# A change to a kernel

A Trainium2 kernel in raw Bass. Each change is traced through the code before it is run; then its result is given, and at the end why.

## The inputs

From the reference program:

~~~python
D_MODEL = 1024
BATCH = 1
SEQ = 256
DEPTH = 1
D_MIX = D_MODEL
RWKV_WIDTH = D_MIX // 2
RWKV_HEAD_DIM = 64
RWKV_HEADS = RWKV_WIDTH // RWKV_HEAD_DIM
DECAY_LORA = 64
ICLR_LORA = 64
GATE_LORA = 128
GLA_V_WIDTH = D_MIX - RWKV_WIDTH
GLA_HEADS = 4
GLA_DV = GLA_V_WIDTH // GLA_HEADS
GLA_DK = GLA_DV // 2
GLA_K_WIDTH = GLA_HEADS * GLA_DK
GLA_GATE_LORA = 16
GLA_TAU = 16.0
GLA_CHUNK = 16
N_GROUPS = 4
EXPERTS_PER_GROUP = 8
N_EXPERTS = N_GROUPS * EXPERTS_PER_GROUP
TOP_K = 2
D_EXPERT = 512
MOE_BLOCK = 128
RMS_EPS = 1e-6
RWKV_GN_EPS = 64e-5
RWKV_SPLITS = (RWKV_WIDTH, RWKV_WIDTH, RWKV_WIDTH, DECAY_LORA, DECAY_LORA, ICLR_LORA, ICLR_LORA, GATE_LORA)
GLA_SPLITS = (GLA_K_WIDTH, GLA_K_WIDTH, GLA_V_WIDTH, GLA_GATE_LORA, GLA_GATE_LORA, GLA_V_WIDTH)
RWKV_COLS = sum(RWKV_SPLITS)
D_IN_PROJ = RWKV_COLS + sum(GLA_SPLITS)
DEPTH_2 = 2
N_EVEN = (DEPTH_2 + 1) // 2
N_ODD = DEPTH_2 // 2
Q_BLOCK = 128
EPS = 1e-6
SB_HEADS = 8
SB_HEAD_DIM = 64
MLA_HEADS = 8
def setup_inputs(seed=0):
    out = dict(first_inputs(seed))
    for name, value in second_inputs(seed + 1).items():
        if name != "x":
            out[name + "_2"] = value
    return out
def setup_inputs(seed=0):
    import zlib
    import numpy as np
    out = dict(_drawn_inputs(seed))
    spreads = {}
    factors = {'rw_ln_b': 4.122,
     'moe_b_coarse': 3.5,
     'moe_b_fine': 3.016,
     'att_q_latent_norm_2': 5.425,
     'att_kv_latent_norm_2': 3.754,
     'att_q_norm_2': 3.385,
     'att_k_norm_2': 4.162,
     'ssm_norm_2': 42.958,
     'ssm_a_re_2': 200.0,
     'dffn_norm_2': 5.68,
     'moe_norm_2': 4.348,
     'ssm_a_im_2': 2.9,
     'ssm_log_dt_2': 2.913,
     'ssm_b_re_2': 2.863,
     'ssm_b_im_2': 3.255,
     'ssm_c_re_2': 2.995,
     'ssm_c_im_2': 2.827}
    for name, (base, spread) in spreads.items():
        noise = np.random.default_rng([zlib.crc32(name.encode()), seed]).standard_normal(out[name].shape)
        drawn = base * np.exp(spread * noise) if base else spread * noise
        out[name] = jnp.asarray(drawn.astype(out[name].dtype))
    for name, factor in factors.items():
        out[name] = (out[name] * factor).astype(out[name].dtype)
    return out
~~~

## The kernel

This version passes the check below. Parts that the changes do not touch are left out, as marked.

~~~python
from contextlib import ExitStack
import numpy as np
import concourse.bass as bass
from concourse import mybir
F32 = mybir.dt.float32
ALU = mybir.AluOpType
ACT = mybir.ActivationFunctionType
AXX = mybir.AxisListType.X
P = 128
T = 256
TT = T // P
D = 1024
KT = D // P
# ... lines 14 to 34 left out
MR, MN, MQK = 32, 64, 96
N_E1, F1 = 32, 512
N_E2, F2 = 8, 3584
FC = 512
NFC = F2 // FC
CAP = P
HALF = CAP // 2
QUART = CAP // 4
THIRDS = 3 * QUART
# ... lines 44 to 49 stand in the diff
                  ("ln2", 8), ("att", 8), ("qlat", 2), ("kvlat", 1), ("dffn", 8), ("ssm", 8), ("moe", 8),
                  ("sd", 4), ("lre", 16), ("lim", 16), ("ldt", 16)):
    PAR[_name] = (_n, _c)
# ... lines 53 to 61 left out
def constants():
# ... lines 63 to 66 left out
    up = same & (r <= c)
# ... lines 68 to 87 left out
    half = MR // 2
# ... lines 89 to 102 left out
        self.banks, self.filled, self.emptied = banks, filled, emptied
        self.at, n = {}, 0
        for name, count in stages:
# ... lines 106 to 110 left out
    def claim(self, pe, n):
        if n >= len(self.banks):
            pe.wait_ge(self.emptied, n - len(self.banks) + 1)
        return self.bank(n)
    def claim_two(self, pe, n, after=-1):
        pe.wait_ge(self.emptied, max(n - len(self.banks) + 2, after + 1))
        return self.bank(n), self.bank(n + 1)
    def take(self, eng, n):
        eng.wait_ge(self.filled, n + 1)
        return self.bank(n)
    def landed(self, eng, n):
        eng.wait_ge(self.emptied, n + 1)
# ... lines 123 to 129 left out
    def settle(self):
        if self.n:
            self.eng.wait_ge(self.sem, self.n)
def block_kernel(nc, a, out):
    ctx = ExitStack()
    with ctx:
# ... lines 136 to 145 left out
        st = sb("st", [P, 96])
        wr = sb("wr", [P, KT, 48])
        slot = [sb(f"slot{i}", [P, KT, FC]) for i in range(3)]
        def pcol(name, i=0, n=1):
            o = PAR[name][0] + i
            return par[:, o:o + n]
# ... lines 152 to 154 left out
        def cst(name, i=0, n=None):
            o, m = C0[name]
            n = m if n is None else n
            return con[:, o + i * n:o + i * n + n]
# ... lines 159 to 165 left out
        psum = [low[:, i, :] for i in range(4)] + [high[:, i, :] for i in range(4)]
# ... lines 167 to 198 left out
        S = sb("S", [P, NCH, 4, HD], stack=rw)
# ... lines 200 to 268 left out
        spare = sb("dense_part", [P, 10, T], stack=ssm)
# ... lines 270 to 288 left out
        xgh = sb("xgh", [P, 2, KT, HALF], stack=packed8)
# ... lines 290 to 292 left out
        rank_o = sb("rank_o", [P, TT, N_E2], stack=packed8)
        wexp_o = sb("wexp_o", [P, TT, N_E2], stack=packed8)
        cnt8 = sb("cnt8", [P, 4, N_E2], stack=packed8)
        hot = sb("hot", [P, 2, N_E2, N_E2], stack=packed8)
        lineup = sb("lineup", [P, N_E2], mybir.dt.uint32, stack=packed8)
# ... lines 298 to 306 left out
        msk = sb("msk", [P, TT, N_E1], stack=ffn)
        rank = sb("rank", [P, TT, N_E1], stack=ffn)
        cnt = sb("cnt", [P, 3], stack=ffn)
# ... lines 310 to 312 left out
        xgT = sb("xgT", [P, 2, KT, CAP], stack=ffn)
# ... lines 314 to 337 left out
        slot_in = [sem(f"slot_in{i}") for i in range(8)]
        v_filled, v_emptied = sem("v_filled"), sem("v_emptied")
        s_filled, s_emptied = sem("s_filled"), sem("s_emptied")
# ... lines 341 to 392 left out
        gu_read = sem("gu_read")
        down_read = sem("down_read")
        gate_read = sem("gate_read")
# ... lines 396 to 409 left out
        V = Ring(psum[0:4], v_filled, v_emptied, [
            ("ln1", 4), ("gl_z", 2)]
            + [(f"gl{d}_{n}", 2) for d in range(DIRS) for n in ("q", "h")] + [(f"gl{d}_{n}", 2) for n in ("own", "y") for d in range(DIRS)]
            + [("kk", 2)]
            + [(f"rw{d}_{n}", c) for d in range(DIRS) for n, c in (("l", 8), ("inv", inv_len), ("g", 2), ("r", 2), ("o", 2), ("s", 1), ("ya", 2), ("s1", 1), ("y", 2))]
            + [("mixT", 2), ("ln2", 3), ("route1", 1), ("ln2c", 1), ("route1b", 1), ("rank1", 1), ("count1", 1),
# ... lines 416 to 426 left out
        S_ = Ring(psum[4:8], s_filled, s_emptied, [
            ("gl_g", 1), ("gl_qk", 2), ("gl_v", 2), ("gl0_kt", 1), ("gl1_kt", 1), ("gl_og", 2),
            ("rw_k", 3), ("rw0_lora", 4), ("rw_rest", 5), ("rw0_tr", 6), ("vt", 2), ("rw0_T2", 1), ("rw1_lora", 2), ("rw0_T2b", 1), ("rw1_lora_a", 2)]
            + [(f"rw0_{n}", c) for n, c in SOLVE_S]
            + [(f"rw1_{n}", c) for n, c in (("tr", 6), ("gate", 2), ("mixg", 2), ("bonus", 1), ("T2", 1), ("T2b", 1)) + SOLVE_S]
            + [("lat", 2)] + [(f"sqk{j}", 1) for j in SQK] + [("headsT", 8), ("sv0", 1), ("turned0", 2), ("turned1", 2), ("sv1", 1)]
# ... lines 433 to 478 left out
        loads, uses = {}, [0] * 6
# ... lines 480 to 487 left out
        uses = [u + N_E1 // 2 - (i in (3, 4)) for i, u in enumerate(uses)]
# ... lines 489 to 494 left out
        ffn_use = list(uses)
        for u in range(NFC):
            for j in range(3):
# ... lines 498 to 504 stand in the diff
            def __init__(self):
                self.filled, self.emptied = sem("mixed_filled"), sem("mixed_emptied")
                self.gate_filled, self.silu = sem("mixed_gate_filled"), sem("mixed_silu")
                self.sel_ready, self.up_copied = sem("mixed_sel_ready"), sem("mixed_up_copied")
                self.up_sum, self.y_half = sem("mixed_up_sum"), sem("mixed_y_half")
# ... lines 510 to 521 stand in the diff
                stages = []
                for k in self.gathers(-1):
                    stages.append((("x", k), self.banks_of(k)))
                for n in range(UNITS + 1):
# ... lines 526 to 534 left out
            def wide(self, k):
                return k < WIDE
            def banks_of(self, k):
                return 2 if self.wide(k) else 1
# ... lines 539 to 542 left out
            def gathers(self, n):
                return [k for k in self.chosen if max(self.first(k) - 2, -1) == n]
            def turns(self, n):
                return [k for k in range(N_E2) if self.at[k, 2] == n]
# ... lines 547 to 553 stand in the diff
                return max(i for i in range(n) if self.wide(self.seq[i][0]))
        mix2 = Mixed()
        class Quads:
# ... lines 557 to 587 left out
        def either(eng, x, inline, dense, packed, gathered=None):
# ... lines 589 to 596 left out
            eng.wait_ge(route_known, 1 if x is moe1 else 2)
# ... lines 598 to 608 left out
        def arrived(eng, name):
            i, n = loads[name]
            eng.wait_ge(slot_in[i], 16 * n)
# ... lines 612 to 619 left out
        def _(sp):
            def load(name, src, ring=None, item=None):
                if isinstance(ring, Ring):
                    sp.wait_ge(ring.filled, item + 1)
                elif ring is not None:
                    sp.wait_ge(ring, item)
# ... lines 626 to 649 left out
            def flat_slot(i):
                return slot[i][:].rearrange("p a b -> p (a b)")
            g1, u1, d1 = a["moe_w_gate"], a["moe_w_up"], a["moe_w_down"]
            def weight(e, j, src):
                i = weight_slot(e, j)
                sp.dma_start(flat_slot(i), src[e]).then_inc(slot_in[i], 16)
            sp.dma_start(wr[:, :, 0:36], a["wr1"].rearrange("(t p) n -> p t n", p=P)).then_inc(router_in, 16)
            sp.dma_start(wr[:, :, 36:44], a["moe_router_2"][0].rearrange("(t p) n -> p t n", p=P)).then_inc(router_in, 16)
            sp.wait_ge(v_filled, V.at["rw0_y"] + 2)
            weight(1, 2, d1)
            sp.wait_ge(s_filled, S_.at["rw1_h"] + 2)
            weight(0, 1, u1)
            sp.wait_ge(v_filled, V.at["rw1_o"] + 2)
            weight(1, 0, g1)
            weight(1, 1, u1)
            sp.wait_ge(v_filled, V.at["rw1_y"] + 2)
# ... lines 666 to 672 left out
            for e in range(2, N_E1):
                if e < N_E1 - 1:
                    sp.wait_ge(gate_read, e - 1)
                    weight(e, 0, g1)
                    sp.wait_ge(gu_read, e - 1)
                    weight(e, 1, u1)
                sp.wait_ge(down_read, e - 1)
# ... lines 680 to 690 left out
            def whole(name, src, ready=None, value=None):
# ... lines 692 to 694 left out
                sp.dma_start(flat_slot(i), src).then_inc(slot_in[i], 16)
# ... lines 696 to 698 left out
            sp.wait_ge(v_filled, V.at["wout2b"] + 1)
# ... lines 700 to 705 left out
            for u in range(1, NFC):
                if u + 1 < NFC:
                    whole(f"f{u + 1}_0", fg[u + 1], gu_read, N_E1 + u)
                    whole(f"f{u + 1}_1", fu[u + 1])
                else:
                    load("s0", a["ssm_w_in_2"][0], gu_read, N_E1 + u)
                    whole("s1", a["ssm_w_glu_2"][0])
# ... lines 713 to 745 stand in the diff
                sp.wait_ge(out_ready, j + 1)
                sp.dma_start(parts[:, t, c, :], x_sb[:, t, c * 512:c * 512 + 512]).then_inc(out_done, 16)
            sp.wait_ge(out_done, 64)
        @block.tensor
        def _(pe):
            def mm(o, l, r, start=True, stop=True):
                return nc.tensor.matmul(o, l, r, start=start, stop=stop)
            def keep_busy(b, n):
                for _ in range(n):
                    mm(b[:, 0:T], ident, cst("causal"))
# ... lines 756 to 890 left out
            def lora(d, i):
                lo = 64 * d
                wt, src = ((w2, 12), (a2, 13))[i]
# ... lines 894 to 914 left out
            half = [slice(64 * c, 64 * c + 64) for c in range(2)]
# ... lines 916 to 1105 left out
            def states(d, between):
# ... lines 1107 to 1115 left out
                def carried(two, chunks):
                    for k in range(4):
                        for e in range(2):
                            for g in chunks:
                                t, c = g // 2, g % 2
                                src = Hc[:, order[0]] if g == order[1] else S[:, g]
# ... lines 1122 to 1177 left out
            def out_proj(names, item, norm, late=None):
                for t in range(TT):
                    for c, name in enumerate(names):
                        if (t, c) == (1, 1):
                            turn(norm, 0)
                        project(V.claim(pe, out_item(item, 2 * t + c))[:, :], arrived(pe, name), t, 0, 512,
# ... lines 1184 to 1203 stand in the diff
                        if norm and (t, c) == (1, 1):
                            turn(norm, 0)
                        pe.wait_ge(se, sn + 2 * t + c - 3)
                        b = S_.bank(sp_ + 2 * t + c)
                        for f in range(4):
                            last = mm(b[:, :], hact[:, parity, f, t * P:t * P + P],
# ... lines 1210 to 1217 stand in the diff
                        b = psum[2 * t + j]
                        for q in range(4):
                            c = (4 * j + q) * P
                            last = nc.tensor.transpose(b[:, q * P:q * P + P], xn[:, t, c:c + P], ident)
# ... lines 1222 to 1237 stand in the diff
                    pe.wait_ge(slot_in[j], 16 * arrived_)
                    for q in range(KT):
                        last = mm(psum[bank % 4][:, :], xgT[:, b, q, :], slot[j][:, q, :], q == 0, q == KT - 1)
# ... lines 1241 to 1258 left out
                def down_proj(n, c, parity, arrived_, before):
                    j = 3 * parity + 2
                    w = slot[j][:].rearrange("p a b -> p (a b)").rearrange("p (t n) -> p t n", t=4)
                    pe.wait_ge(slot_in[j], 16 * arrived_)
# ... lines 1263 to 1271 left out
                    if c < x.nfc - 1:
                        last.then_inc(down_read, 1)
# ... lines 1274 to 1280 left out
                def loaded(i, k, c, j):
# ... lines 1282 to 1333 left out
                i = x.count // 2 - 1
                down_proj(n, x.nfc - 1, (x.nfc + x.nfc - 1) % 2, loaded(i, 1, x.nfc - 1, 2), x.count - 1)
                scatter(x.count - 1)
# ... lines 1337 to 1344 stand in the diff
                    b = m.lane(k) % 2
                    if part == 0 and c == 0:
                        ring.landed(pe, ring.at["x", k] + m.banks_of(k) - 1)
# ... lines 1348 to 1359 left out
                    if ROOM[k] == THIRDS and part == 0:
                        gate, up = weights(n, 0), weights(n, 1)
                        for q in range(KT):
                            for i in range(4):
                                c_ = slice(QUART * min(i, 2), QUART * min(i, 2) + QUART)
                                last = mm(psum[7][QUART * i:QUART * i + QUART, :], xgT[:, b, q, c_],
                                          (up if i == 3 else gate)[:, q, :], q == 0, q == KT - 1)
# ... lines 1367 to 1373 stand in the diff
                                          up[:, q + KT // 2 * i, :], q == 0, q == KT // 2 - 1)
                        last.then_inc(ring.filled, 1)
                        return
                    if part == 0:
                        o = ring.claim(pe, ring.at["hid", n])
                        weights(n, 0)
# ... lines 1380 to 1389 stand in the diff
                def turn_hidden(n):
                    ring.landed(pe, ring.at["hid", n])
# ... lines 1392 to 1396 left out
                def down_proj(n):
# ... lines 1398 to 1400 left out
                    lane = m.lane(k)
                    if m.wide(k) and c == 0 and lane:
                        pe.wait_ge(m.y_emptied, 2 * lane)
# ... lines 1404 to 1425 left out
                    else:
                        if c == 0 and lane:
                            pe.wait_ge(m.yh_emptied, lane)
# ... lines 1429 to 1435 left out
                    if c < NFC - 1:
                        last.then_inc(down_read, 1)
                def scatter(k):
                    if m.wide(k):
                        pe.wait_ge(m.y_emptied, 2 * m.lane(k) + 2)
                    else:
                        pe.wait_ge(m.yh_emptied, m.lane(k) + 1)
# ... lines 1443 to 1453 left out
                def turn_choice(k):
                    o = ring.claim(pe, ring.at["selT", k])
                    src, r = (sel, ROOM[k]) if m.wide(k) else (selh, CAP)
# ... lines 1457 to 1556 left out
            def gather_mixed(k):
                m, ring = mix2, mix2.ring
                lane, b = m.lane(k), m.lane(k) % 2
                pe.wait_ge(m.sel_ready, m.chosen.index(k) + 1)
                src, width = sel if m.wide(k) else selh, ROOM[k]
                per = KT // m.banks_of(k)
# ... lines 1563 to 1570 left out
            def experts(x, rank_item, count_item, *sparse):
# ... lines 1572 to 1581 left out
                def rank_second():
                    mm(b[:, n:2 * n], cst("before"), msk[:, 1, 0:n], False, True).then_inc(V.filled, 1)
                def count_second():
                    mm(ahead[:, 0:n], cst("ones"), msk[:, 1, 0:n], False, True).then_inc(V.filled, 1)
                if x is moe1:
                    rank_second()
                    count_second()
# ... lines 1589 to 1595 stand in the diff
                if x is moe1:
                    gather_quad(0)
# ... lines 1598 to 1655 left out
            def stick_sums(hp):
# ... lines 1657 to 1664 left out
                mm(middle, cst("ones"), lf[:, :, 2, :], False, True).then_inc(scores.filled, 1)
# ... lines 1666 to 1776 left out
            hid, out_ = (V.filled, V.emptied, V.at["ffn"]), (S_.filled, S_.emptied, S_.at["ffn_last"])
# ... lines 1778 to 1878 left out
        def _(act):
            own = Own(act, act_own)
            def f(o, i, func, bias=0.0, scale=1.0, **k):
                return nc.scalar.activation(o, i, func, bias=bias, scale=scale, **k)
# ... lines 1883 to 1890 left out
            whole = lambda b: b[:, :]
# ... lines 1892 to 2028 left out
            def gathered(x):
                def one(i, k, base, first, last):
                    at = {n: j for j, n in enumerate(x.items(first, last))}
                    ph = x.phase(k, first)
                    for c in range(x.nfc):
                        act.wait_ge(x.x_filled, base + at[f"gate{c}"] + 1)
                        if not (first and c == 0):
                            up = at[f"up{c - 1}"] if c else x.back[f"up{x.nfc - 1}"]
# ... lines 2037 to 2171 left out
            f(p16(0), pcol("ldt", 0, 16), ACT.Exp).then_inc(s5_val, 1)
# ... lines 2173 to 2210 left out
            for t in range(TT):
# ... lines 2212 to 2214 left out
                root(f"moe{t}", st[:, 6 + t:7 + t], st[:, 4 + t:5 + t])
                scale_tile("moe", t)
            for t in range(TT):
# ... lines 2218 to 2223 stand in the diff
                    rows_ = slice(0, ROOM[k])
                    if m.wide(k):
                        act.wait_ge(m.gate_filled, m.gates_before(n) + 1)
                        src = psum[7]
                    else:
                        src = ring.take(act, ring.at["hid", n])
                    act.sem_inc(gate_read, 1)
                    if n:
                        ring.landed(act, ring.at["hid", n - 1])
                    f(sgx[rows_, :], src[rows_, :], ACT.Silu).then_inc(m.silu, 1)
                    if ROOM[k] == THIRDS:
                        b = ring.take(act, ring.at["hid", n])
                        f(part[:, 0, :], b[HALF:CAP, :], ACT.Copy).then_inc(m.up_copied, 1)
            either(act, moe2, True, dense, packed)
        @block.gpsimd
        def _(pool):
# ... lines 2240 to 2243 left out
            def do(ins):
                own(ins)
                own.settle()
# ... lines 2247 to 2262 left out
            pool.sem_inc(rw_kd, 1)
# ... lines 2264 to 2275 left out
            pool.sem_inc(rw_side, 1)
# ... lines 2277 to 2284 left out
            pool.sem_inc(cum, 1)
# ... lines 2286 to 2318 left out
        def _(dve):
            own = Own(dve, dve_own)
            vec = nc.vector
            def tt(o, x, y, op):
                return vec.tensor_tensor(o, x, y, op)
            def ts(o, x, s1, op0, s2=None, op1=None):
                return vec.tensor_scalar(o, x, s1, s2, op0, op1) if op1 is not None else \
                    vec.tensor_scalar(o, x, s1, None, op0)
            def stt_(o, x, s, y, op0, op1):
                return vec.scalar_tensor_tensor(out=o, in0=x, scalar=s, in1=y, op0=op0, op1=op1)
            def do(ins):
                own(ins)
                own.settle()
# ... lines 2332 to 2336 left out
            def spread(col, n):
                return col.unsqueeze(2).to_broadcast([col.shape[0], col.shape[1], n])
# ... lines 2339 to 2680 left out
            def logits1(t):
                b = V.take(dve, tile_item("route1", t))
                stt_(lg[:, t, :], b[:, 0:36], st[:, 84 + t:85 + t], row("rb"), ALU.mult, ALU.add).then_inc(V.emptied, 1)
                V.landed(dve, tile_item("route1", t))
            def two_of(k, n, t):
                do(vec.max(top[:, t, :], lm[:, t, 0:n]))
                ts(msk[:, t, 0:n], lm[:, t, 0:n], top[:, t, 1:2], ALU.is_ge).then_inc(chosen_two, 1)
# ... lines 2688 to 2719 left out
            def unit_hidden(hid, n, silus, parity, blocks):
                vf, ve, vp, done = hid
                for f in blocks:
# ... lines 2723 to 2725 left out
                    tt(hact[:, parity, f, :], b[:, T:2 * T], sg[:, f % 2, :], ALU.mult).then_inc(ve, 1)
            def unit_out(out_, sn, credit, weight, added=None):
                sf, se, sp_ = out_
                dve.wait_ge(se, sn + credit)
                for t in range(TT):
                    for c in range(2):
                        dve.wait_ge(sf, sn + 2 * t + c + 1)
                        b = S_.bank(sp_ + 2 * t + c)
                        o = x_sb[:, t, c * 512:c * 512 + 512]
                        stt_(o, b[:, :], weight(t), o, ALU.mult, ALU.add).then_inc(se, 3 if added and (t, c) == (1, 1) else 1)
                        if added is not None:
                            dve.wait_ge(se, sn + 2 * t + c + 1)
                            added(t, c)
                dve.sem_inc(down_read, 1)
            def unit(hid, out_, n, sn, credit, silus, parity, weight):
                unit_hidden(hid, n, silus, parity, range(4))
                dve.sem_inc(gu_read, 1)
                dve.sem_inc(gate_read, 1)
                unit_out(out_, sn, credit, weight)
            def dense(x):
                for t in range(TT):
                    for j in range(2):
                        dve.wait_ge(x.again_filled, 2 * t + j + 1)
                        tt(hT[:, 4 * j:4 * j + 4, t * P:t * P + P], psum[2 * t + j].rearrange("p (k c) -> p k c", k=4),
                           spread(pcol("ln2" if x is moe1 else "moe", 4 * j, 4), P), ALU.mult).then_inc(x.again_emptied, 1)
                dve.sem_inc(x.hid_emptied, 4)
                dve.sem_inc(x.out_emptied, 4)
# ... lines 2753 to 2759 stand in the diff
                with dve.Fori(0, x.count * x.nfc // 2) as i:
                    for s in range(2):
# ... lines 2762 to 2764 left out
                dve.wait_ge(x.out_emptied, 4 + 4 * x.count * x.nfc)
            def gathered(x):
# ... lines 2767 to 2771 left out
                def take(n):
                    dve.wait_ge(x.x_filled, n + 1)
                def places(n, bank, b):
                    for j in range(2):
                        take(n + j)
                        for k in range(4):
                            c = 4 * j + k
                            ins = ts(xgT[:, b, c, :], psum[(bank + j) % 4][:, k * CAP:k * CAP + CAP], pcol(gain, c),
                                     ALU.mult)
                        ins.then_inc(x.x_emptied, 1)
                def outputs(e):
# ... lines 2783 to 2785 left out
                    dve.sem_inc(down_read, 1)
# ... lines 2787 to 2794 left out
                def one(i, k, base, first, last):
# ... lines 2796 to 2801 left out
                    for c in range(x.nfc):
                        dve.wait_ge(x.silu, x.nfc * e + c + 1)
                        dve.sem_inc(gate_read, 1)
                        dve.sem_inc(x.x_emptied, 1)
# ... lines 2806 to 2810 left out
                        tt(hsb[:, :], psum[(ph + at[f"up{c}"]) % 4][:, :], sgx[:, :], ALU.mult).then_inc(x.x_emptied, 1)
                        dve.sem_inc(gu_read, 1)
# ... lines 2813 to 2821 left out
                dve.sem_inc(x.y_emptied, 2)
                dve.sem_inc(x.z_emptied, 2)
# ... lines 2824 to 2830 left out
                outputs(x.count - 1)
                add(x.count - 1)
# ... lines 2833 to 2846 stand in the diff
                    if m.wide(m.seq[n][0]):
                        vec.tensor_copy(hTs[:, :, 0:w], b[:, 0:4 * w].rearrange("p (f c) -> p f c", f=4)
# ... lines 2849 to 2851 left out
                def gated(n):
# ... lines 2853 to 2863 left out
                    else:
                        tt(hsb[0:HALF, :], b[HALF:CAP, :], sgx[0:HALF, :], ALU.mult).then_inc(ring.emptied, 1)
                    dve.sem_inc(gu_read, 1)
                def outputs(n):
                    k, c = m.seq[n]
                    lane = m.lane(k)
                    if ROOM[k] == THIRDS:
                        dve.wait_ge(m.y_filled, 2 * lane + 1)
                        vec.tensor_copy(yacc[0:THIRDS, 0:512], psum[4][0:THIRDS, :])
                        vec.tensor_copy(yacc[HALF:THIRDS, 512:1024], psum[4][THIRDS:CAP, :]).then_inc(m.y_emptied, 1)
                        dve.wait_ge(m.y_filled, 2 * lane + 2)
                        o = yacc[0:HALF, 512:1024]
                        signal(vec.tensor_copy(o, psum[5][0:HALF, :]), m.y_half, sum(w == THIRDS for w in ROOM[:k + 1]))
                        tt(o, psum[5][HALF:CAP, :], o, ALU.add).then_inc(m.y_emptied, 1)
                    elif m.wide(k):
                        for h in range(2):
                            dve.wait_ge(m.y_filled, 2 * lane + h + 1)
                            vec.tensor_copy(yacc[:, h * 512:h * 512 + 512], psum[4 + h][:, :]).then_inc(m.y_emptied, 1)
                    else:
                        dve.wait_ge(m.yh_filled, m.lane(k) + 1)
                        vec.tensor_copy(yacch[:, :], psum[6][:, :]).then_inc(m.yh_emptied, 1)
                    dve.sem_inc(down_read, 1)
                def add(k):
                    for j in range(4):
# ... lines 2888 to 2890 left out
                        stt_(o, b[:, :], wexp_o[:, t, k:k + 1], o, ALU.mult, ALU.add).then_inc(ring.emptied, 1)
                        if k == m.scatters(UNITS + 1)[-1]:
                            ring.landed(dve, ring.at["z", k] + j)
                            dve.sem_inc(out_ready, 1)
                def turned_choice(k):
# ... lines 2896 to 2903 stand in the diff
                    if n:
                        turned_hidden(n - 1)
                    if n < UNITS:
                        gated(n)
                    if m.ends(n - 1):
                        outputs(n - 1)
# ... lines 2910 to 2916 stand in the diff
                    add(k)
            def places(g):
                ring = quads1.ring
                for j in range(2):
                    b = ring.take(dve, ring.at["x", g] + j)
                    tt(xgT[:, g % 2, 4 * j:4 * j + 4, :], b[:, :].rearrange("p (q c) -> p q c", q=4),
                       spread(pcol("ln2", 4 * j, 4), P), ALU.mult).then_inc(ring.emptied, 1)
# ... lines 2924 to 2990 left out
            def in_order(b):
                n = N_E2
# ... lines 2993 to 3000 stand in the diff
                own(ts(pos, b[:, 0:n], THIRDS + 0.5, ALU.is_ge))
                own.settle()
                dve.sem_inc(V.emptied, 1)
            def enough_room():
                spare, pos = cnt8[:, 3, :], cnt8[:, 2, :]
                own(vec.tensor_reduce(cnt[:, 1:2], spare, AXX, ALU.add))
                own(vec.tensor_reduce(cnt[:, 2:3], pos, AXX, ALU.add))
                own.settle()
# ... lines 3009 to 3014 stand in the diff
            def by_order(src, dst):
                n = N_E2
                for t in range(TT):
                    do(tt(hot[:, 1], hot[:, 0], tiled(src[:, t, 0:n], n), ALU.mult))
                    do(vec.tensor_reduce(dst[:, t, :], hot[:, 1], AXX, ALU.add))
            def by_expert(o):
                return o.rearrange("p (m c) -> p m c", m=4)
            def choose_quad(g):
                m = quads1
                for t in range(TT):
                    ins = tt(by_expert(sel[:, g % 2, t, :]), tiled(cst("iota")[:, 0:QUART], 4),
                             spread(rank[:, t, 4 * g:4 * g + 4], QUART), ALU.is_equal)
                ins.then_inc(m.sel_ready, 1)
# ... lines 3028 to 3038 stand in the diff
                stt_(rank[:, :, 0:n], b[:, 0:2 * n].rearrange("p (t e) -> p t e", t=TT), 1.0, msk[:, :, 0:n],
                     ALU.add, ALU.mult).then_inc(V.emptied, 1)
                V.landed(dve, item)
                own.settle()
                do(ts(rank[:, :, 0:n], rank[:, :, 0:n], -1.0, ALU.add))
            scaled = hact[:, :, :, :].rearrange("p t a b -> p t (a b)")
            def half_scale(t, c):
                cols = slice(c * 512, c * 512 + 512)
                tt(scaled[:, t, cols], x_sb[:, t, cols], row("lnf")[:, cols], ALU.mult).then_inc(half_scaled, 1)
# ... lines 3048 to 3058 left out
            vec.tensor_reduce(cnt[:, 0:1], b[:, 0:N_E1], AXX, ALU.max).then_inc(V.emptied, 1)
# ... lines 3060 to 3095 left out
            dve.sem_inc(mixed, 1)
# ... lines 3097 to 3407 left out
            hid, out_ = (V.filled, V.emptied, V.at["ffn"], silu_done), (S_.filled, S_.emptied, S_.at["ffn_last"])
# ... lines 3409 to 3436 left out
            dve.sem_inc(s5_lagged, 1)
            turns = lambda k, jj: rot[:, k, 4 * jj:4 * jj + 4, :].unsqueeze(1).to_broadcast([P, 2, 4, NSTEP])
            def s5_inputs(jj):
                own.settle()
                dve.wait_ge(S_.filled, S_.at["s5in"] + 4 * jj + 4)
# ... lines 3442 to 3493 left out
            piece_turned("moe", 1, 1)
            piece_mean("moe", 1)
# ... lines 3496 to 3507 stand in the diff
_RAW = ["x", "rw_g2", "att_w_q_up_2", "att_w_kv_up_2", "moe_router_2"]
def across(w, width=FC):
# ... lines 3510 to 3515 left out
def wide(w):
    return w.reshape(w.shape[0], P, -1)
# ... lines 3518 to 3589 left out
~~~

## The check

Each version is built for the chip and then run in the instruction-level simulator with its race detector on. The run must end, and the outputs must be finite and agree with the reference within bounds. A version can fail by a data race, a semaphore race, a deadlock, NaN or inf, wrong values, a read of memory that it has not written, or a refusal by the build. The simulator fills memory that was never written with NaN and refuses most reads of bytes that still belong to an earlier tile.

## Change 1, to the kernel above

~~~diff
--- before.py
+++ after.py
@@ -44,6 +44,17 @@
 ROOM = (CAP, THIRDS, THIRDS) + (HALF,) * 5
 WIDE = sum(w > HALF for w in ROOM)
 UNITS = N_E2 * NFC
+FIXED = 0
+LAST = N_E2 - 1
+AHEAD = 3
+PLACES = (1, 4, 2, 3, 7, 5, 0)
+def load_turn(n, j):
+    return (3 * n - 1, 3 * n, 3 * n + 4)[j]
+def load_place(n, j):
+    return PLACES[load_turn(n, j) % len(PLACES)]
+def load_count(n, j):
+    v = load_turn(n, j)
+    return v // 7 + {6: 2, 1: 0}.get(v % 7, 1)
 PAR = {}
 _n = 0
 for _name, _c in (("ln1", 8), ("mu", 15), ("w0", 8), ("a0", 8), ("k_k", 4), ("k_a", 4), ("r_k", 4), ("gb", 4),
@@ -498,7 +509,7 @@
                 use(f"f{u}_{j}", 2 if j == 2 else 3 * (u % 2) + j)
         for n, i in (("s0", 3), ("s1", 4), ("s2", 5)):
             use(n, i)
-        moe2_use = list(uses)
+        moe2_use = list(uses) + [1, 1]
         moe1 = Experts("moe1", N_E1, 1, moe1_use, S_.at["rw1_h"] + 1)
         moe2 = Experts("moe2", N_E2, NFC, moe2_use, S_.at["glu"] + 3)
         class Mixed:
@@ -510,12 +521,12 @@
                 self.y_filled, self.y_emptied = sem("mixed_y_filled"), sem("mixed_y_emptied")
                 self.yh_filled, self.yh_emptied = sem("mixed_yh_filled"), sem("mixed_yh_emptied")
                 wide = [(k, c) for k in range(WIDE) for c in range(NFC)]
-                half = [(k, c) for k in range(WIDE, N_E2) for c in range(NFC)]
-                self.seq, due = [], 0
+                half = [(k, c) for k in (LAST, *range(WIDE, LAST)) for c in range(NFC)]
+                self.seq, due = [], AHEAD
                 for n in range(UNITS):
                     k, c = (wide if wide and n == due else half).pop(0)
                     if k < WIDE:
-                        due = n + (4 if ROOM[k] == CAP and c < NFC - 1 else 2)
+                        due = n + ((4 if c > 1 else 3) if ROOM[k] == CAP and c < NFC - 1 else 2)
                     self.seq.append((k, c))
                 self.at = {u: n for n, u in enumerate(self.seq)}
                 self.chosen = sorted(range(N_E2), key=self.first)
@@ -547,7 +558,7 @@
             def scatters(self, n):
                 return [k for k in range(N_E2) if self.at[k, NFC - 1] + 2 == n]
             def lane(self, k):
-                return k if self.wide(k) else k - WIDE
+                return k if self.wide(k) else (k - WIDE + 1) % (N_E2 - WIDE)
             def gates_before(self, n):
                 return sum(self.wide(k) for k, _ in self.seq[:n])
             def wide_before(self, n):
@@ -713,33 +724,44 @@
                 whole(f"f{u}_2", fd[u], down_read, N_E1 + u)
             whole("s2", a["ssm_w_glu_2"][1], down_read, N_E1 + NFC - 1)
             g2_, u2_, d2_ = a["moe_w_gate_2"], a["moe_w_up_2"], a["moe_w_down_2"]
-            sp.wait_ge(v_emptied, V.at["glub"] + 1)
+            def fixed(n, j):
+                s = load_place(n, j)
+                sp.dma_start(flat_slot(s), (g2_, u2_, d2_)[j][FIXED * NFC + mix2.seq[n][1]]).then_inc(slot_in[s], 16)
+            sp.wait_ge(gu_read, N_E1 + NFC)
+            fixed(0, 0)
+            fixed(0, 1)
+            sp.wait_ge(down_read, N_E1 + NFC)
+            fixed(1, 0)
+            sp.wait_ge(v_filled, V.at["u"] + 4)
+            fixed(1, 1)
+            sp.wait_ge(s_filled, S_.at["s5in"] + 16)
+            fixed(0, 2)
             sp.wait_ge(s_filled, S_.at["glu"] + 4)
+            fixed(2, 0)
+            expert_of = {}
+            def chunk(n, j):
+                k, c = mix2.seq[n]
+                s = load_place(n, j)
+                src = (g2_, u2_, d2_)[j]
+                if k == LAST:
+                    src = src[FIXED * NFC + c]
+                else:
+                    if k not in expert_of:
+                        expert_of[k] = sp.value_load(lineup[0:1, k:k + 1], min_val=0, max_val=N_E2 - 1)
+                    src = src[bass.ds(expert_of[k] * NFC + c, 1), :, :].rearrange("o p n -> (o p) n")
+                sp.dma_start(flat_slot(s), src).then_inc(slot_in[s], 16)
+            sp.wait_ge(v_filled, V.at["glub"] + 1)
             sp.wait_ge(lined_up, 1)
-            expert_of = {}
-            def chunk(n):
-                k, c = mix2.seq[n]
-                return bass.ds(expert_of[k] * NFC + c, 1)
-            for n in range(UNITS + 1):
+            chunk(3, 0)
+            for n in range(2, UNITS + 1):
                 if n < UNITS:
-                    k, c = mix2.seq[n]
-                    if c == 0:
-                        expert_of[k] = sp.value_load(lineup[0:1, k:k + 1], min_val=0, max_val=N_E2 - 1)
-                    s = 3 * (n % 2)
-                    if n >= 2:
-                        sp.wait_ge(gate_read, N_E1 + n - 1)
-                    sp.dma_start(flat_slot(s), g2_[chunk(n), :, :].rearrange("o p n -> (o p) n")
-                                 ).then_inc(slot_in[s], 16)
-                    if n >= 2:
-                        sp.wait_ge(gu_read, N_E1 + NFC + n - 1)
-                    sp.dma_start(flat_slot(s + 1), u2_[chunk(n), :, :].rearrange("o p n -> (o p) n")
-                                 ).then_inc(slot_in[s + 1], 16)
-                if n:
-                    s = 3 * ((n - 1) % 2) + 2
-                    if n >= 3:
-                        sp.wait_ge(down_read, N_E1 + NFC + n - 2)
-                    sp.dma_start(flat_slot(s), d2_[chunk(n - 1), :, :].rearrange("o p n -> (o p) n")
-                                 ).then_inc(slot_in[s], 16)
+                    if n > 3:
+                        sp.wait_ge(down_read, N_E1 + NFC + n - 3)
+                        chunk(n, 0)
+                    sp.wait_ge(gate_read, N_E1 + n - 1)
+                    chunk(n, 1)
+                sp.wait_ge(gu_read, N_E1 + NFC + n - 1)
+                chunk(n - 1, 2)
             parts = out[0].rearrange("(t p) (c d) -> p t c d", p=P, c=2)
             for j in range(4):
                 t, c = j // 2, j % 2
@@ -1184,20 +1206,21 @@
                                 late if (t, c) == (0, 0) else None).then_inc(V.filled, 1)
             def expert_hidden(parity, loaded, hid, vn, blocks, at=None):
                 vf, ve, vp = hid
-                i = 3 * parity if at is None else at
-                gate, up = slot[i:i + 2]
-                pe.wait_ge(slot_in[i], 16 * loaded[0])
-                pe.wait_ge(slot_in[i + 1], 16 * loaded[1])
+                places = at or (3 * parity, 3 * parity + 1)
+                gate, up = slot[places[0]], slot[places[1]]
+                pe.wait_ge(slot_in[places[0]], 16 * loaded[0])
+                pe.wait_ge(slot_in[places[1]], 16 * loaded[1])
                 for f in blocks:
                     pe.wait_ge(ve, vn + f - 3)
                     b = V.bank(vp + f)
                     project_T(b[:, 0:T], gate, f * P)
                     project_T(b[:, T:2 * T], up, f * P).then_inc(vf, 1)
-            def expert_down(parity, loaded, hid, out_, vn, sn, norm=None):
+            def expert_down(parity, loaded, hid, out_, vn, sn, norm=None, at=None):
                 vf, ve, vp = hid
                 sf, se, sp_ = out_
-                down = slot[3 * parity + 2][:].rearrange("p a b -> p (a b)").rearrange("p (t n) -> p t n", t=4)
-                pe.wait_ge(slot_in[3 * parity + 2], 16 * loaded[2])
+                place = 3 * parity + 2 if at is None else at
+                down = slot[place][:].rearrange("p a b -> p (a b)").rearrange("p (t n) -> p t n", t=4)
+                pe.wait_ge(slot_in[place], 16 * loaded[2])
                 pe.wait_ge(ve, vn + 4)
                 for t in range(TT):
                     for c in range(2):
@@ -1210,8 +1233,8 @@
                                       down[:, f, c * 512:c * 512 + 512], f == 0, f == 3)
                         last.then_inc(sf, 3 if norm and (t, c) == (1, 1) else 1)
             def expert(parity, loaded, hid, out_, vn, sn, at=None):
-                expert_hidden(parity, loaded, hid, vn, range(4), at)
-                expert_down(parity, loaded, hid, out_, vn, sn)
+                expert_hidden(parity, loaded, hid, vn, range(4), at and at[:2])
+                expert_down(parity, loaded, hid, out_, vn, sn, None, at and at[2])
             def dense(x):
                 for t in range(TT):
                     for j in range(2):
@@ -1222,16 +1245,22 @@
                         last.then_inc(x.again_filled, 1)
                 pe.wait_ge(x.again_emptied, 4)
                 hid, out_ = (x.hid_filled, x.hid_emptied, 0), (x.out_filled, x.out_emptied, 0)
-                pairs = x.count * x.nfc // 2
-                whole = pairs - 1 if x is moe1 else pairs
+                if x is moe2:
+                    with pe.Fori(0, N_E2) as i:
+                        for s in range(NFC):
+                            at = [load_place(s, j) for j in range(3)]
+                            k = [x.used[at[j]] + 3 * i + load_count(s, j) for j in range(3)]
+                            n = 4 * NFC * i + 4 * s + 4
+                            expert(s % 2, k, hid, out_, n, n, at)
+                    return
+                whole = x.count // 2 - 1
                 with pe.Fori(0, whole) as i:
                     for s in range(2):
                         k = [x.used[3 * s + j] + i + 1 for j in range(3)]
                         expert(s, k, hid, out_, 8 * i + 4 * s + 4, 8 * i + 4 * s + 4)
-                if x is moe1:
-                    n = 8 * whole + 4
-                    expert(0, [x.used[j] + pairs for j in range(3)], hid, out_, n, n)
-                    expert(1, [1, 1, x.used[5] + pairs], hid, out_, n + 4, n + 4, 6)
+                n = 8 * whole + 4
+                expert(0, [x.used[j] + whole + 1 for j in range(3)], hid, out_, n, n)
+                expert(1, [1, 1, x.used[5] + whole + 1], hid, out_, n + 4, n + 4, (6, 7, 5))
             def gathered(x):
                 def hidden(bank, b, half, parity, arrived_, at=None):
                     j = (3 * parity if at is None else at) + half
@@ -1337,8 +1366,8 @@
             def packed(x):
                 m, ring = mix2, mix2.ring
                 def weights(n, j):
-                    s = 3 * (n % 2) + j
-                    pe.wait_ge(slot_in[s], 16 * (x.used[s] + n // 2 + 1))
+                    s = load_place(n, j)
+                    pe.wait_ge(slot_in[s], 16 * (x.used[s] + load_count(n, j)))
                     return slot[s]
                 def hidden(n, part):
                     k, c = m.seq[n]
@@ -1367,7 +1396,7 @@
                         last.then_inc(m.gate_filled, 1)
                         return
                     if ROOM[k] == THIRDS:
-                        o, up = ring.claim(pe, ring.at["hid", n]), slot[3 * (n % 2) + 1]
+                        o, up = ring.claim(pe, ring.at["hid", n]), slot[load_place(n, 1)]
                         for q in range(KT // 2):
                             for i in range(2):
                                 last = mm(o[HALF * i:HALF * i + HALF, :], xgT[:, b, q + KT // 2 * i, 0:HALF],
@@ -1380,10 +1409,9 @@
                         weights(n, 1)
                     else:
                         o = ring.bank(ring.at["hid", n])
-                    s = 3 * (n % 2)
                     for q in range(4 * part, 4 * part + 4):
                         for h in range(2):
-                            last = mm(o[64 * h:64 * h + 64, :], xgh[:, b, q, :], slot[s + h][:, q, :],
+                            last = mm(o[64 * h:64 * h + 64, :], xgh[:, b, q, :], slot[load_place(n, h)][:, q, :],
                                       q == 0, q == KT - 1)
                     if part:
                         last.then_inc(ring.filled, 1)
@@ -1589,7 +1617,7 @@
                 else:
                     count_second()
                     rank_second()
-                keep_busy(psum[7], 2 if x is moe1 else 9)
+                keep_busy(psum[7], 2 if x is moe1 else 3)
                 V.landed(pe, max(rank_item, count_item))
                 pe.wait_ge(normed, TT * NORMS.index("ln2" if x is moe1 else "moe") + TT)
                 S_.landed(pe, x.last_s)
@@ -2218,6 +2246,7 @@
                 act.wait_ge(logit_max, TT + t + 1)
                 f(wexp[:, t, 0:8], lm[:, t, 0:8], ACT.Exp, bias=st[:, 14 + t:15 + t])
                 f(st[:, 18 + t:19 + t], top[:, t, 1:2], ACT.Exp, bias=st[:, 14 + t:15 + t]).then_inc(logit_exp, 1)
+            f(st[:, 94:95], cst("ones")[:, 0:1], ACT.Silu)
             def packed(x):
                 m, ring = mix2, mix2.ring
                 for n, (k, c) in enumerate(m.seq):
@@ -2753,7 +2782,7 @@
                 if x is moe2:
                     for u, (k, c) in enumerate(mix2.seq):
                         unit((x.hid_filled, x.hid_emptied, 0, x.dense_silu), (x.out_filled, x.out_emptied, 0),
-                             4 * u, 4 * u, 4, 4 * u, u % 2, lambda t: wexp_o[:, t, k:k + 1])
+                             4 * u, 4 * u, 4, 4 * u, u % NFC % 2, lambda t: wexp_o[:, t, k:k + 1])
                     dve.wait_ge(x.out_emptied, 4 + 4 * UNITS)
                     dve.sem_inc(out_ready, 4)
                     return
@@ -2833,14 +2862,6 @@
                 dve.wait_ge(x.z_emptied, 4 * x.count + 2)
             def packed(x):
                 m, ring = mix2, mix2.ring
-                def places(k):
-                    dst, width = xgT if m.wide(k) else xgh, ROOM[k]
-                    per = KT // m.banks_of(k)
-                    for j in range(m.banks_of(k)):
-                        b = ring.take(dve, ring.at["x", k] + j)
-                        tt(dst[:, m.lane(k) % 2, per * j:per * j + per, 0:width],
-                           b[:, 0:per * width].rearrange("p (q c) -> p q c", q=per),
-                           spread(pcol("moe", per * j, per), width), ALU.mult).then_inc(ring.emptied, 1)
                 def turned_hidden(n):
                     b = ring.take(dve, ring.at["hT", n])
                     w = ROOM[m.seq[n][0]]
@@ -2896,8 +2917,6 @@
                     b = ring.take(dve, ring.at["selT", k])
                     dst, r = (selT, ROOM[k]) if m.wide(k) else (selTh, CAP)
                     vec.tensor_copy(dst[0:r, :], b[0:r, 0:T]).then_inc(ring.emptied, 1)
-                for k in m.gathers(-1):
-                    places(k)
                 for n in range(UNITS + 1):
                     for k in m.gathers(n):
                         choose_mixed(k)
@@ -2910,7 +2929,7 @@
                     for k in m.scatters(n):
                         add(k)
                     for k in m.gathers(n):
-                        places(k)
+                        places_mixed(k)
                     for k in m.turns(n):
                         turned_choice(k)
                 for k in m.scatters(UNITS + 1):
@@ -2993,8 +3012,12 @@
                 iota = cst("iota")[:, 0:n]
                 key, pos, spare = cnt8[:, 1, :], cnt8[:, 2, :], cnt8[:, 3, :]
                 do(stt_(key, b[:, 0:n], float(n), iota, ALU.mult, ALU.subtract))
+                do(ts(key[:, FIXED:FIXED + 1], key[:, FIXED:FIXED + 1], -4096.0, ALU.add))
                 do(vec.max(pos, key))
                 vec.max_index(lineup[:, :], pos, key).then_inc(lined_up, 1)
+            def rooms(b):
+                n = N_E2
+                key, pos, spare = cnt8[:, 1, :], cnt8[:, 2, :], cnt8[:, 3, :]
                 do(tt(hot[:, 0], tiled(key, n), spread(pos, n), ALU.is_equal))
                 own(vec.tensor_reduce(cnt[:, 0:1], b[:, 0:n], AXX, ALU.max))
                 own(ts(spare, b[:, 0:n], HALF + 0.5, ALU.is_ge))
@@ -3009,6 +3032,7 @@
                 own(ts(cnt[:, 1:2], cnt[:, 1:2], WIDE + 0.5, ALU.is_ge))
                 do(ts(cnt[:, 2:3], cnt[:, 2:3], sum(w == CAP for w in ROOM) + 0.5, ALU.is_ge))
                 do(tt(cnt[:, 1:2], cnt[:, 1:2], cnt[:, 2:3], ALU.max))
+                do(tt(cnt[:, 1:2], cnt[:, 1:2], spare[:, FIXED:FIXED + 1], ALU.max))
                 do(ts(cnt[:, 1:2], cnt[:, 1:2], 2.0, ALU.mult))
                 do(ts(cnt[:, 0:1], cnt[:, 0:1], CAP + 0.5, ALU.is_ge))
                 signal(stt_(over[:, :], cnt[:, 0:1], 2.0, cnt[:, 1:2], ALU.mult, ALU.max), route_known, 2)
@@ -3028,11 +3052,21 @@
             def choose_mixed(k):
                 m = mix2
                 dst, width, copies = (sel, ROOM[k], 1) if m.wide(k) else (selh, HALF, 2)
+                at = rank[:, :, FIXED:FIXED + 1] if k == LAST else rank_o[:, :, k:k + 1]
                 for t in range(TT):
                     for i in range(copies):
                         ins = ts(dst[:, m.lane(k) % 2, t, i * width:i * width + width], cst("iota")[:, 0:width],
-                                 rank_o[:, t, k:k + 1], ALU.is_equal)
+                                 at[:, t, :], ALU.is_equal)
                 ins.then_inc(m.sel_ready, 1)
+            def places_mixed(k):
+                m, ring = mix2, mix2.ring
+                dst, width = xgT if m.wide(k) else xgh, ROOM[k]
+                per = KT // m.banks_of(k)
+                for j in range(m.banks_of(k)):
+                    b = ring.take(dve, ring.at["x", k] + j)
+                    tt(dst[:, m.lane(k) % 2, per * j:per * j + per, 0:width],
+                       b[:, 0:per * width].rearrange("p (q c) -> p q c", q=per),
+                       spread(pcol("moe", per * j, per), width), ALU.mult).then_inc(ring.emptied, 1)
             def ranks(x, item):
                 n = x.count
                 b = V.take(dve, item)
@@ -3496,12 +3530,16 @@
             piece_scale("moe", 1)
             logits2(1)
             two_of(2, 8, 1)
-            in_order(V.take(dve, V.at["count2"]))
+            counts = V.take(dve, V.at["count2"])
+            in_order(counts)
             ranks(moe2, V.at["rank2"])
-            by_order(rank, rank_o)
             for k in mix2.gathers(-1):
                 choose_mixed(k)
+            rooms(counts)
             enough_room()
+            for k in mix2.gathers(-1):
+                places_mixed(k)
+            by_order(rank, rank_o)
             two_weights(2, N_E2)
             by_order(wexp, wexp_o)
             either(dve, moe2, True, dense, packed)
~~~

### Trace

1. Hunks in order:
   - New constants `FIXED`, `LAST`, `AHEAD`, `PLACES` and the helpers `load_turn/place/count`.
   - `moe2_use` gains entries for slots 6 and 7.
   - `Mixed.seq` puts expert place 7 first; `lane` is rotated.
   - SP load schedule over slots 1,4,2,3,7,5,0, with waits on `gate_read`, `gu_read`, `down_read`, `v_filled`, `s_filled`.
   - PE `expert_hidden/down`, the dense loop and packed `weights` take explicit places.
   - `keep_busy` goes from 9 to 3; ACT gets a dummy Silu into `st[:, 94:95]`.
   - DVE: parity becomes `u % NFC % 2`; `places` moves out as `places_mixed`; `in_order` is split into `in_order` and `rooms`; `cnt[:, 1:2]` takes in `spare[:, FIXED]`; `choose_mixed` reads `rank` for `LAST`; the tail is reordered.

2. Load turns. Gates take 3n-1, ups 3n, downs 3n+4: residues 2, 0, 1 mod 3, so no two loads share a turn. Gate(0) has turn -1: `PLACES[6]` = 0 and count -1 + 2 = 1. Turn 6 is place 0 with count 2. Turn 8 is place 4 with 1 + 0 = 1, right because turn 1 does not exist. Turn 7 is place 1 with count 2. The counts agree with the number of DMAs into each slot.

3. Does a load overwrite a slot still being read?
   - `chunk(n, 1)`, turn 3n, replaces turn 3n-7, gate(n-2). The wait `gate_read, N_E1 + n - 1` covers it.
   - `chunk(n-1, 2)`, turn 3n+1, replaces up(n-2), covered by `gu_read ... + n - 1`.
   - `chunk(n, 0)` replaces down(n-4), covered by `down_read ... + n - 3`.
   - For n=4: gate turn 11, place 7, replaces down(0), and the wait is +1. For n=55 the same algebra holds.

4. First loads. Slots 0 and 1 follow `gu_read, N_E1 + NFC`, and slot 2 follows `down_read, N_E1 + NFC`. Slot 3 (`s0`) follows the "u" items, slot 5 (`s2`) follows "glu", slot 4 (`s1`) follows "glub". The declaration of slot 7 and the bodies using `s0` to `s2` are left out; nothing printed contradicts these waits.

5. Sequence. Units 0,1,2 are (7,0),(7,1),(7,2); unit 3 is (0,0), due 6; 4,5 are (7,3),(7,4); 6 is (0,1); 7,8 are (7,5),(7,6); 9 is (0,2). `gathers(-1)` is [7] alone, and `first(0)` = 3 puts place 0 in `gathers(1)`. `lane(7)` = 5 % 5 = 0, `lane(3)` = 1, `lane(6)` = 4: the order in which the half experts come.

6. Is place 7 really expert 0? `key` is 8·count - iota, and the fixed column loses 4096. With counts up to 256 it stays at or below -2048, while other keys are at least -7. It sorts last. If expert 0 exceeds `HALF`, `spare[:, FIXED:FIXED + 1]` raises the dense route.

7. Dense loop: n = 7i + s moves turns by 21i, so the place repeats and the count grows by 3i, matching `3 * i + load_count(s, j)`. The parity `u % NFC % 2` equals PE's `s % 2`. Both sides agree.

8. The ACT dummy reads the constant `ones` and writes `st` column 94; no printed line reads that column. No tensor is added.

9. The reordered DVE tail. Old sequence: `in_order(V.take(dve, V.at["count2"]))`, which ended with `dve.sem_inc(V.emptied, 1)`, then `ranks(moe2, V.at["rank2"])`. New sequence: `in_order(counts)`, `ranks(...)`, `choose_mixed(7)`, `rooms(counts)`. The increment for count2 now sits in `rooms`, after `ranks`. `ranks` itself contains `.then_inc(V.emptied, 1)` and then `V.landed(dve, item)`, which is `wait_ge(self.emptied, n + 1)`. Can that wait still be met?

10. It depends on which of the two items has the lower index. That stage list is in a left-out line, but the printed lines fix it.
   - PE, for moe2, issues `count_second()` before `rank_second()`, each with `.then_inc(V.filled, 1)`, and `V.take` of count2 comes first. A ring whose `take` waits for `filled >= n + 1` puts the first-filled item lower.
   - `V.landed(pe, max(rank_item, count_item))` needs a `max` only if the order differs between layers, and moe1 lists rank1 before count1.

11. Test the opposite order against the version that passes. With rank2 = m and count2 = m+1, the old count increment would bring `emptied` to m+1 before `ranks` ran. `V.landed(rank2)`, waiting for m+1, would pass at once. The following `ts(rank, rank, -1.0)` would then read `rank` with no wait on the `stt_` that writes it: `own.settle()` does not cover it, since that instruction signals only `V.emptied`. The Trainium skill's VectorE page states that the engine's drain does not make a same-engine read-after-write safe without a semaphore, so the race detector would have objected. The passing version therefore implies count2 = m and rank2 = m+1.

12. Run the new order with those indices. Earlier items leave `emptied` = m. `in_order` adds nothing. The `stt_` of `ranks` brings it to m+1. `V.landed(dve, m+1)` needs m+2. The missing increment is `dve.sem_inc(V.emptied, 1)` in `rooms`, later on this same DVE queue. Could another engine supply it? Both `V.emptied` increments for these items are DVE's, and PE stands at `V.landed(pe, max(...))`, also needing m+2, so later V items cannot be produced after it.

13. Remaining pieces. `places_mixed(7)` precedes `by_order`, but `choose_mixed` reads `rank[:, :, FIXED:FIXED + 1]` for `LAST`, so unset `rank_o` is not read. `rooms` still finds `key` and sorted `pos` in `cnt8`, written behind `do`. These close, yet lie behind the stall.

14. Weighing. Slot rotation, counts, lanes and the fallback hold on the printed lines. The one fault is the count2 release moved behind a wait that counts it; it is met on every schedule, in straight-line code before the routing branch. The left-out stage order leaves some doubt, narrowed by step 11. The forecast is that DVE waits for ever inside `ranks(moe2, ...)`, and PE, ACT and SP stop behind it.

Verdict before the run: it deadlocks (chance of passing: 8 in 100).

### Result

The version deadlocked.

~~~text
DeadlockException: Deadlock detected!
simulate(): machine quiescent with 5 timeline(s) still parked — deadlock:
  Core 0: DVE waits for an instruction of its own.
  The program has branches, so an instruction said to be still to come may never run.
  Core 0: DVE is stuck at I-15112 (EventSemaphore, just before kernel.py:2355): v_emptied (Sem120) is 239 and must be >= 240. DVE I-15125 (EventSemaphore, just before kernel.py:3029) would add 1, but comes 10 instructions after this wait, on the same engine.
  Core 0: SP is stuck at I-361 (DMACopy, kernel.py:752): gate_read (Sem183) is 32 and must be >= 33. ACT I-11870 (EventSemaphore, just before kernel.py:1910) would add 1, but comes 4 instructions after I-11859, where ACT is stuck; 111 more instructions would add to it.
  Core 0: PE is stuck at I-7290 (EventSemaphore, just before kernel.py:774): v_emptied (Sem120) is 239 and must be >= 240. DVE I-15125 (EventSemaphore, just before kernel.py:3029) would add 1, but comes 10 instructions after I-15112, where DVE is stuck.
  Core 0: PL is stuck at I-17115 (EventSemaphore, just after kernel.py:2272): barrier_Pool_Activation_PE_DVE_SP_gather (Sem96) is 0 and must be >= 4. SP I-17112 (Drain, just after kernel.py:769) would add 1, but comes 232 instructions after I-361, where SP is stuck; 3 more instructions would add to it.
  Core 0: ACT is stuck at I-11859 (TensorLoad, kernel.py:609): route_known (Sem180) is 1 and must be >= 2. DVE I-15140 (TensorScalarPtr, kernel.py:2357) would add 1, but comes 19 instructions after I-15112, where DVE is stuck.
~~~

## Trying a fix

Step 12 found it: DVE holds `v_emptied` at 239 and wants 240 in `ranks`, while `rooms` adds the missing count2 release only afterwards. `ranks` needs only its own write, which is increment 239; PE keeps its wait for 240, which protects the counts bank until `rooms` has read it.

~~~diff
--- before.py
+++ after.py
@@ -3073,5 +3073,5 @@
                 stt_(rank[:, :, 0:n], b[:, 0:2 * n].rearrange("p (t e) -> p t e", t=TT), 1.0, msk[:, :, 0:n],
                      ALU.add, ALU.mult).then_inc(V.emptied, 1)
-                V.landed(dve, item)
+                V.landed(dve, item - 1 if x is moe2 else item)
                 own.settle()
                 do(ts(rank[:, :, 0:n], rank[:, :, 0:n], -1.0, ALU.add))
~~~

With 238 earlier releases, the `stt_` in `ranks` brings 239, so the wait proves that write and passes. The release in `rooms` follows on the same queue, and PE passes at 240 only after the counts are read. The first layer keeps its wait. The main risk is a fault that the stall hid: the early `places_mixed` needs a gather ahead of the branch, and the slot schedule has not yet run past its first loads. Chance of passing: 82 in 100.

The patched version passed the check.

The run confirms that the stall is gone and that no second fault shows in the simulator; the patched version was not run on a chip. The patch cures the fault: the wait still covers the `stt_`, and count2 is released only after `rooms` has read it. It gives up nothing of the change, but ties `ranks` to the ring order. Calling `rooms(counts)` ahead of `ranks` would also mend it, undoing part of the reordering.

## Why change 1 failed

The rule, from the code and confirmed by the message: a ring wait `eng.wait_ge(self.emptied, n + 1)` needs `n + 1` releases in all, whichever items they belong to. It can never pass when a release that it needs to reach that number comes only after it on the same engine. The patched wait also stands before the release of count2, but it passes because the `stt_` makes up the lower number. In the passing kernel `in_order` released count2 before `ranks` was called.

A chip would hang too: the Trainium skill's PSUM page calls the VectorE queue strict FIFO, so the later increment cannot overtake the wait (not run).

The trace in hindsight. Step 12 decided it. Steps 10 and 11 inferred the ring order of count2 and rank2, since the stage list is left out; the printed counts, with the missing increment in `rooms`, settle that count2 is the earlier item, and the pass of the patched version, whose wait is one lower for moe2, agrees. Step 4 also leaned on left-out bodies for slots 3, 4 and 5; the patched version keeps those loads unchanged, and its pass raised no race there in the simulator.

To carry over. When a release of a counting ring semaphore is moved later on an engine, look for waits on that same count between its old and new place, including a wait that an engine uses only for its own write.
